# A change to a kernel

A Trainium2 kernel in Tile for eight cores. Each change is traced through the code before it is run; then its result is given, and at the end why.

## The inputs

From the reference program:

~~~python
D_MODEL = 1024
BATCH = 1
SEQ = 1024
DEPTH = 1
D_MIX = D_MODEL
D_HGRN = D_MIX // 2
D_CONV = D_MIX - D_HGRN
HGRN_HEAD_DIM = 128
HGRN_HEADS = D_HGRN // HGRN_HEAD_DIM
CHUNK = 64
CONV_WIDTH = 31
CONV_PAD = CONV_WIDTH // 2
N_IN = 5 * D_HGRN + 2 * D_CONV
PEER_HEADS = 8
PEER_KEYS = 128
PEER_EXPERTS = PEER_KEYS * PEER_KEYS
PEER_TOPK = 16
PEER_DKEY = 256
PEER_HALF = PEER_DKEY // 2
PEER_BLOCK = 128
EPS = 1e-6
kernel_name = 'hgrn2_conformer_peer_hybrid_encoder'
_drawn_inputs = setup_float32
def setup_float32(seed: int = 0) -> dict:
    key = jax.random.key(0)
    ks = jax.random.split(key, 24)
    nrm = jax.random.normal
    f32 = jnp.float32
    Dm = D_MODEL
    return {
        'x': nrm(ks[0], (BATCH, SEQ, Dm), f32),
        'c': nrm(ks[1], (BATCH, Dm), f32),
        'ada_w': nrm(ks[2], (DEPTH, Dm, 6 * Dm), f32) * (0.5 * Dm ** -0.5),
        'ada_b': nrm(ks[3], (DEPTH, 6 * Dm), f32) * 0.02,
        'norm_mix_g': 1.0 + 0.05 * nrm(ks[4], (DEPTH, Dm), f32),
        'w_in': nrm(ks[5], (DEPTH, Dm, N_IN), f32) * Dm ** -0.5,
        'lb_gamma_fwd': 0.1 * nrm(ks[6], (DEPTH + 1, D_HGRN), f32),
        'lb_gamma_bwd': 0.1 * nrm(ks[7], (DEPTH + 1, D_HGRN), f32),
        'hgrn_norm_g': 1.0 + 0.05 * nrm(ks[8], (DEPTH, D_HGRN), f32),
        'conv_w': nrm(ks[9], (DEPTH, CONV_WIDTH, D_CONV), f32) * CONV_WIDTH ** -0.5,
        'conv_b': 0.02 * nrm(ks[10], (DEPTH, D_CONV), f32),
        'conv_ln_g': 1.0 + 0.05 * nrm(ks[11], (DEPTH, D_CONV), f32),
        'conv_ln_b': 0.02 * nrm(ks[12], (DEPTH, D_CONV), f32),
        'w_out': nrm(ks[13], (DEPTH, D_MIX, Dm), f32) * D_MIX ** -0.5,
        'norm_ffn_g': 1.0 + 0.05 * nrm(ks[14], (DEPTH, Dm), f32),
        'peer_wq': nrm(ks[15], (DEPTH, Dm, PEER_HEADS * PEER_DKEY), f32) * Dm ** -0.5,
        'peer_keys1': nrm(ks[16], (DEPTH, PEER_KEYS, PEER_HALF), f32) * PEER_HALF ** -0.5,
        'peer_keys2': nrm(ks[17], (DEPTH, PEER_KEYS, PEER_HALF), f32) * PEER_HALF ** -0.5,
        'peer_u': nrm(ks[18], (DEPTH, PEER_EXPERTS, Dm), f32) * Dm ** -0.5,
        'peer_v': nrm(ks[19], (DEPTH, PEER_EXPERTS, Dm), f32),
        'final_ada_w': nrm(ks[20], (Dm, 2 * Dm), f32) * (0.5 * Dm ** -0.5),
        'final_ada_b': 0.02 * nrm(ks[21], (2 * Dm,), f32),
        'final_norm_g': 1.0 + 0.05 * nrm(ks[22], (Dm,), f32),
    }
def setup_float32(seed=0):
    import zlib
    import numpy as np
    out = dict(_drawn_inputs(seed))
    spreads = {}
    factors = {'norm_mix_g': 2.798,
     'lb_gamma_fwd': 8.0,
     'lb_gamma_bwd': 8.0,
     'hgrn_norm_g': 3.813,
     'conv_b': 16.163,
     'conv_ln_g': 11.946,
     'conv_ln_b': 29.683,
     'norm_ffn_g': 3.073}
    for name, (base, spread) in spreads.items():
        noise = np.random.default_rng([zlib.crc32(name.encode()), seed]).standard_normal(out[name].shape)
        drawn = base * np.exp(spread * noise) if base else spread * noise
        out[name] = __import__('jax').numpy.asarray(drawn.astype(out[name].dtype))
    for name, factor in factors.items():
        out[name] = (out[name] * factor).astype(out[name].dtype)
    return out
def setup_inputs():
    return {k: jnp.asarray(v).astype(jnp.bfloat16) for k, v in setup_float32(0).items()}
~~~

## The kernel

This version passes the check below. Parts that the changes do not touch are left out, as marked.

~~~python
import numpy as np
import ml_dtypes
import concourse.bass as bass
import concourse.tile as tile
from concourse import mybir
from concourse.kernels.custom_comms.mesh import tile_mesh_einops_device
F32 = mybir.dt.float32
BF = mybir.dt.bfloat16
I32 = mybir.dt.int32
ALU = mybir.AluOpType
ACT = mybir.ActivationFunctionType
AX = mybir.AxisListType
# ... lines 13 to 15 left out
EPS = 1e-6
# ... lines 17 to 27 left out
def kernel(tc, ins, outs):
# ... lines 29 to 73 left out
    with es:
# ... lines 75 to 79 left out
        def pt(name):
            return psT.tile([128, 1024], BF, tag="t", name=name)
        def pf2(name):
            return psA.tile([128, 2048], BF, tag="f", name=name, bufs=1)
# ... lines 84 to 91 left out
        nc.vector.memset(epsb[:], EPS)
# ... lines 93 to 105 left out
        fp = front.enter_context(tc.sbuf_pool(name="front", bufs=1))
        fp2 = front.enter_context(tc.sbuf_pool(name="front2", bufs=2))
        def rsqrt(dst, src):
            n, w = src.shape
            nc.gpsimd.tensor_scalar(dst, src, EPS, None, ALU.add)
            nc.gpsimd.tensor_tensor(dst, dst, mhalf[0:n, 0:w], ALU.pow)
        def rsqrt_dve(dst, src):
            n, w = src.shape
            v, y, u = [fp.tile([128, 8], F32, name="nt", tag=f"nt{j}")[0:n, 0:w] for j in range(3)]
            nc.vector.tensor_scalar(v, src, EPS, None, ALU.add)
            nc.vector.tensor_scalar(u.bitcast(I32), v.bitcast(I32), 1, None, ALU.logical_shift_right)
            nc.vector.tensor_scalar(y.bitcast(I32), u.bitcast(I32), -1.0, float(0x5f3759df), ALU.mult, ALU.add)
            for it in range(3):
                nc.vector.tensor_mul(u, y, y)
                nc.vector.tensor_mul(u, u, v)
                nc.vector.tensor_scalar(u, u, -0.5, 1.5, ALU.mult, ALU.add)
                nc.vector.tensor_mul(dst if it == 2 else y, y, u)
        def rsqrt_act(dst, src):
            n = src.shape[0]
            nc.scalar.activation(dst, src, ACT.Ln, bias=epsb[0:n])
            nc.scalar.activation(dst, dst, ACT.Exp, scale=-0.5)
# ... lines 127 to 143 left out
        fadaw = fp.tile([128, 8, 256], BF, name="fadaw", tag="h3")
# ... lines 145 to 151 left out
        for i in range(8):
            if i >= 4:
                late.append(i)
                continue
# ... lines 156 to 180 left out
        tp = pf2("tpv")
# ... lines 182 to 197 left out
        tp = pf2("tpa")
# ... lines 199 to 211 left out
        def square(i):
            acc = ssx[i // 2][:, i % 2:i % 2 + 1]
            if i in (2, 3):
                nc.vector.tensor_tensor_reduce(junk2[:], xs[:, i, :], xs[:, i, :], 1.0 / D, 0.0, ALU.mult, ALU.add, acc)
            else:
                nc.scalar.activation(junk[:], xs[:, i, :], ACT.Square, scale=1.0 / 32, accum_out=acc)
# ... lines 218 to 220 left out
        def xtr(i):
            tp = pt("tpx")
# ... lines 223 to 231 left out
        def build_dg(m, a, b):
            W, n = slice(a, b), b - a
            nc.gpsimd.affine_select(out=dgs[m // 2][:, m % 2, W, :],
                                    in_=cwv[:, m, W].unsqueeze(2).broadcast_to([128, n, 128]),
# ... lines 236 to 254 left out
        nc.vector.tensor_copy(keys[0:1, :, 0:1], ssx[0][0:1, 0:1].unsqueeze(1).broadcast_to([1, 2, 1]))
# ... lines 256 to 262 left out
        tp = pf2("tpc")
# ... lines 264 to 266 left out
        tpv = pt("tpv")
# ... lines 268 to 279 left out
        A1 = fp.tile([128, 8], F32, name="A1")
        nc.vector.scalar_tensor_tensor(A1[:], modC[:, 8:16], 1.0, col[:, 0:8], ALU.add, ALU.mult)
        wgc = persist.tile([128, 8, 1536], BF, name="wgc", tag="wgc")
        nc.vector.tensor_copy(wgc[0:1, 0, 0:1], A1[0:1, 0:1])
# ... lines 284 to 286 left out
        nc.vector.tensor_copy(cmask[0:1, 0:1], A1[0:1, 0:1])
        nc.sync.dma_start(out=cmask[:], in_=cm_d[:, :])
        un0 = persist.tile([128, 4, 1024], BF, name="un0", tag="ws")
        nc.vector.tensor_copy(un0[0:1, 0, 0:1], A1[0:1, 0:1])
        nc.sync.dma_start(out=un0[:], in_=ins["peer_u"][0][0:512, :].rearrange("(c p) d -> p c d", p=128))
        B1 = modC[:, 0:8]
        B1b = fp.tile([128, 8], BF, name="B1b")
        nc.vector.tensor_copy(B1b[:], B1)
        for j in range(2, 4):
            if j == 3:
                build_dg(0, 0, 10)
            rsqrt(rsx[j][:], ssx[j][:])
        xevac(0, tps[0], nc.vector.tensor_copy)
        xevac(1, tps[1], nc.vector.tensor_copy)
        tps = [xtr(2), xtr(3)]
        xscale(4)
        lbd = fp.tile([128, 4], F32, name="lbd")
        lb = fp.tile([128, 1], F32, name="lb")
        omlb = fp.tile([128, 1], F32, name="omlb")
        nomlb = fp.tile([128, 1], F32, name="nomlb")
        nc.vector.tensor_sub(lbd[:, 0:1], col[:, 8:9], col[:, 9:10])
        nc.vector.tensor_sub(lbd[:, 1:2], col[:, 10:11], col[:, 11:12])
        nc.vector.tensor_sub(lbd[:, 2:3], lbd[:, 1:2], lbd[:, 0:1])
        nc.vector.scalar_tensor_tensor(lbd[:, 3:4], lbd[:, 2:3], flags[:, 0:1], lbd[:, 0:1], ALU.mult, ALU.add)
        nc.scalar.activation(lb[:], lbd[:, 3:4], ACT.Sigmoid)
        nc.scalar.activation(omlb[:], lbd[:, 3:4], ACT.Sigmoid, scale=-1.0)
        xevac(2, tps[0], nc.scalar.copy)
        xevac(3, tps[1], nc.scalar.copy)
        warm(3, smask[:])
        tps = [xtr(4), xtr(5)]
        xscale(6)
        wz = fp.tile([128, 8, 128], BF, name="wz", tag="bba")
        wqs = fp.tile([128, 8, 128], BF, name="wqs", tag="bbb")
        for k in range(8):
            nc.vector.tensor_scalar(wz[:, k, :], wh[:, 1, k, :], A1[:, k:k + 1], None, ALU.mult)
        xevac(4, tps[0], nc.scalar.copy)
        xevac(5, tps[1], nc.vector.tensor_copy)
        pzs = {}
        def zproj(hf):
# ... lines 326 to 333 stand in the diff
        nc.vector.tensor_scalar(nomlb[:], omlb[:], -1.0, None, ALU.mult)
        wv = fp.tile([128, 8, 128], BF, name="wv", tag="c1")
        bz = fp.tile([128, 4], F32, name="bz")
        ps = pa("pb1")
        for j in range(2):
            for k in range(8):
                nc.tensor.matmul(ps[:, j:j + 1], lhsT=wh[:, j, k, :], rhs=B1b[:, k:k + 1], start=(k == 0), stop=(k == 7))
        nc.vector.tensor_copy(bz[:, 0:2], ps[:, 0:2])
        nc.vector.tensor_scalar(bz[:, 2:4], ps[:, 0:2], 0.5, None, ALU.mult)
        sso = fp.tile([128, 4], F32, name="sso")
        nc.gpsimd.memset(sso[:], 1.0)
        hoT = fp.tile([128, 8, 160], BF, name="hoT")
        ab = fp.tile([128, 2, 8, 2], F32, name="ab")
        for j, v in enumerate((A1[:], B1)):
            for e in range(2):
                nc.gpsimd.tensor_scalar(ab[:, j, :, e], v, flags[:, 1 + e:2 + e], None, ALU.mult)
        for k in range(8):
            nc.gpsimd.tensor_scalar(wv[:, k, :], wh[:, 2, k, :], A1[:, k:k + 1], None, ALU.mult)
        HS = [slice(0, 512), slice(512, 1024)]
        g1bc = fp.tile([128, 1024], BF, name="g1bc")
        g1d = fp.tile([128, 8, 128], BF, name="g1d", tag="abc")
        g1p = []
        def spread(hf):
            ps = pa("pbc")
            for kk in range(4):
                nc.tensor.matmul(ps[:, kk * 128:(kk + 1) * 128], lhsT=ones[:], rhs=g1d[:, hf * 4 + kk, :], start=True, stop=True)
            g1p.append(ps)
        def sso_squares():
            nc.scalar.activation(junk[:], xo[:], ACT.Square, scale=1.0 / 32, accum_out=sso[:, 0:1])
            nc.scalar.activation(junk[0:32, :], xh[:], ACT.Square, scale=1.0 / 32, accum_out=sso[0:32, 1:2])
            rsqrt(sso[:, 2:4], sso[:, 0:2])
        sg = fp.tile([128, 1024], F32, name="sg", tag="h1")
        qz = fp.tile([128, 1024], F32, name="qz", tag="h3")
        kf = fp.tile([128, 1024], BF, name="kf", tag="r5")
        logf = fp.tile([128, 1024], F32, name="logf", tag="h2")
        for hf in range(2):
            if hf == 1:
                sso_squares()
                zproj(1)
            nc.scalar.activation(sg[:, HS[hf]], pzs[hf][:], ACT.Sigmoid, bias=bz[:, 1:2])
            nc.vector.tensor_scalar(kf[:, HS[hf]], sg[:, HS[hf]], nomlb[:], omlb[:], ALU.mult, ALU.add)
            if hf == 0:
                nc.vector.tensor_tensor(g1d[:], ident[:].unsqueeze(1).broadcast_to([128, 8, 128]),
                                        modC[:, 16:24].unsqueeze(2).broadcast_to([128, 8, 128]), ALU.mult)
                for k in range(8):
                    nc.vector.tensor_scalar(wqs[:, k, :], wh[:, 0, k, :], A1[:, k:k + 1], None, ALU.mult)
        nc.scalar.preload_act_table_set("natural_log_exp_and_others")
        for hf in range(2):
            nc.scalar.activation(logf[:, HS[hf]], sg[:, HS[hf]], ACT.Ln, scale=omlb[:], bias=lb[:])
        for b in range(2):
            spread(b)
            nc.scalar.copy(g1bc[:, HS[b]], g1p[b][:])
        bvt = fp.tile([128, 128], BF, name="bvt")
        ps = pa("pb2")
        for k in range(8):
            nc.tensor.matmul(ps[:, 0:128], lhsT=B1b[:, k:k + 1].broadcast_to([128, 128]), rhs=wh[:, 2, k, :],
# ... lines 390 to 393 left out
        xnh = fp.tile([32, 1024], BF, name="xnh", tag="r2")
# ... lines 395 to 408 left out
        def scan_b(hf):
            nc.vector.tensor_tensor_scan(bb[:, HS[hf]], smask[:], logf[:, HS[hf]], 0.0, ALU.mult, ALU.add)
# ... lines 411 to 416 left out
        def queries_act(hf, ps):
            nc.scalar.activation(qz[:, HS[hf]], ps[:], ACT.Tanh, scale=0.5, bias=bz[:, 2:3])
            nc.scalar.activation(qh[:, HS[hf]], ps[:], ACT.Identity, scale=0.5, bias=bz[:, 2:3])
        def queries_mul(hf):
            nc.vector.scalar_tensor_tensor(qf[:, HS[hf]], qz[:, HS[hf]], 1.0, qh[:, HS[hf]], ALU.add, ALU.mult)
# ... lines 422 to 438 left out
        def mk_bl(hf, eng):
            eng.tensor_tensor(bl[:, N8[hf], :], b3[:, N8[hf], 63:64].broadcast_to([128, 8, 64]), b3[:, N8[hf], :], ALU.subtract)
        def mk_bm(hf, eng):
            eng.tensor_tensor(bm[:, N8[hf], :], b3[:, N8[hf], :], b3[:, N8[hf], 31:32].broadcast_to([128, 8, 64]), ALU.subtract)
        def exp_state(hf):
            nc.scalar.activation(e4[:, HS[hf]], blf[:, HS[hf]], ACT.Exp)
            nc.scalar.activation(an[hf][:], b3[:, N8[hf], 63], ACT.Exp)
        def exp_1(hf):
            nc.scalar.activation(e1[:, HS[hf]], bmf[:, HS[hf]], ACT.Exp)
        def exp_2(hf):
            nc.scalar.activation(e2[:, HS[hf]], bmf[:, HS[hf]], ACT.Exp, scale=-1.0)
        def exp_3(hf):
            nc.scalar.activation(e3[:, HS[hf]], bb[:, HS[hf]], ACT.Exp)
        def mk_ku(hf):
            nc.vector.tensor_mul(ku[:, HS[hf]], kf[:, HS[hf]], e4[:, HS[hf]])
        def tr_ku(hf):
            tp = pt("tku")
# ... lines 456 to 462 left out
        def mk_abc(hf):
            nc.gpsimd.tensor_copy(abc[:, :, 1:8], an[hf][:, 1:8].unsqueeze(1).broadcast_to([128, 128, 7]))
# ... lines 465 to 472 left out
        def scan_s(hf, pu):
            if hf == 1:
                nc.vector.scalar_tensor_tensor(pu[:, :, 0], Sb0[:].rearrange("p (d n) -> p d n", n=8)[:, :, 7], an[1][:, 0:1],
                                               pu[:, :, 0], ALU.mult, ALU.add)
            nc.vector.tensor_tensor_scan((Sb0, Sb1)[hf][:], abc[:].rearrange("p d n -> p (d n)"),
                                         pu[:].rearrange("p d n -> p (d n)"), 0.0, ALU.mult, ALU.add)
        def mk_rel(hf):
            H, N = HS[hf], N8[hf]
            nc.vector.tensor_mul(qr[:, H], qf[:, H], e1[:, H])
# ... lines 482 to 484 left out
        def mk_qe(hf):
            nc.vector.tensor_mul(qe[:, HS[hf]], qf[:, HS[hf]], e3[:, HS[hf]])
# ... lines 487 to 495 left out
        def scores_mask(hf, ps):
            nc.vector.copy_predicated(sT[:, hf * 4:(hf + 1) * 4, :], cmask[:].unsqueeze(1).broadcast_to([128, 4, 128]), ps[:].rearrange("p (i t) -> p i t", i=4))
        def outputs(hf, eng):
            ps = pa("po")
            for i in range(4):
                t = hf * 4 + i
                nc.tensor.matmul(ps[:, i * 128:(i + 1) * 128], lhsT=vv[:, t, :], rhs=sT[:, t, :], start=True, stop=False)
                for j in range(0 if t else 1, 2):
                    n = 2 * t + j
                    nc.tensor.matmul(ps[:, i * 128 + j * 64:i * 128 + (j + 1) * 64], lhsT=SbS[(n - 1) // 8][:, :, (n - 1) % 8],
# ... lines 506 to 513 left out
        cyb = fp.tile([128, 4, 128], BF, name="cyb")
        def gate_mm(ps, ms):
            for m in ms:
                for k in range(8):
                    nc.tensor.matmul(ps[:, m * 128:(m + 1) * 128], lhsT=wg[:, k, m * 128:(m + 1) * 128],
                                     rhs=hoT[:, k, 16:144], start=(k == 0), stop=(k == 7))
        def gate_act(ps):
            nc.scalar.activation(gs[:], ps[:].rearrange("p (m t) -> p m t", m=4), ACT.Tanh, scale=0.5)
        def gate_mul(ps):
            nc.vector.scalar_tensor_tensor(sgate[:], gs[:], 1.0, ps[:].rearrange("p (m t) -> p m t", m=4), ALU.add, ALU.mult)
        def conv_in_mm(m):
            pz = pa("pca")
            for k in range(8):
                nc.tensor.matmul(pz[:, 160:320], lhsT=wc[:, k, 512 + m * 128:512 + (m + 1) * 128],
                                 rhs=hoT[:, k, :], start=(k == 0), stop=(k == 7))
            for k in range(8):
                nc.tensor.matmul(pz[:, 0:160], lhsT=wc[:, k, m * 128:(m + 1) * 128],
                                 rhs=hoT[:, k, :], start=(k == 0), stop=(k == 7))
            return pz
        def conv_in_mul(m, pz):
            csg = fp2.tile([128, 160], F32, name="csg")
            nc.scalar.activation(csg[:], pz[:, 160:320], ACT.Tanh, scale=0.5)
            nc.vector.scalar_tensor_tensor(hc[m][:], csg[:], 1.0, pz[:, 0:160], ALU.add, ALU.mult)
        def conv(m):
            pc = pa("pcv")
            for w in range(31):
                nc.tensor.matmul(pc[:, 0:128], lhsT=dgs[m // 2][:, m % 2, w, :], rhs=hc[m][:, w + 1:w + 129],
                                 start=(w == 0), stop=(w == 30))
            nc.scalar.activation(cyb[:, m, :], pc[:, 0:128], ACT.Identity, bias=col2[:, 20 + m:21 + m])
            nc.scalar.activation(cy[:, m, :], pc[:, 0:128], ACT.Identity, bias=col2[:, 20 + m:21 + m])
        pv0 = values(0)
        scan_b(0)
        mk_bl(0, nc.vector)
        scan_b(1)
        exp_state(0)
# ... lines 549 to 581 stand in the diff
        nc.gpsimd.memset(zz[:, 1, :, 0:32], 0.0)
        nc.gpsimd.memset(zz[:, 2, :, 0:32], 0.0)
# ... lines 584 to 593 stand in the diff
        mk_rel(0)
        mk_qe(0)
        mk_abc(1)
        pv1 = values(1)
        exp_1(1)
        exp_2(1)
        exp_3(1)
        queries_mul(1)
        mk_rel(1)
        vcopy(1, pv1)
        tp1 = tr_ku(1)
        cp_ku(1, tp1)
        ps0 = scores_mm(0)
        scores_mask(0, ps0)
        pz0 = conv_in_mm(0)
        pu1 = updates(1)
        ps1 = scores_mm(1)
        mk_qe(1)
        scores_mask(1, ps1)
        scan_s(1, pu1)
        conv_in_mul(0, pz0)
        osend = fp.tile([128, 8, 128], BF, name="osend", tag="r5")
        outputs(0, nc.scalar.copy)
        pz1 = conv_in_mm(1)
        conv_in_mul(1, pz1)
        pg = pa("pg")
        gate_mm(pg, range(4))
        gate_act(pg)
        outputs(1, nc.vector.tensor_copy)
        pz2 = conv_in_mm(2)
        build_dg(2, 0, 16)
        build_dg(2, 16, 31)
        build_dg(3, 0, 16)
        wo = persist.tile([128, 8, 1024], BF, name="wo", tag="w16", bufs=3)
        for a in range(2):
            nc.sync.dma_start(out=wo[:, a * 4:(a + 1) * 4, :], in_=w_out[a * 512:(a + 1) * 512, :].rearrange("(k p) c -> p k c", p=128))
        orecv = fp.tile([128, 8, 128], BF, name="orecv", tag="r2")
# ... lines 631 to 633 left out
        def u_transpose(c, act):
            un = un0[:, c, :] if c < 4 else un1[:, c - 4, :]
            tp = pt("tu")
            for k in range(8):
                nc.tensor.transpose(tp[:, k * 128:(k + 1) * 128], un[:, k * 128:(k + 1) * 128], ident[:])
            eng = nc.scalar.copy if act else nc.vector.tensor_copy
            eng(uT[:, c, :, :], tp[:].rearrange("p (k t) -> p k t", k=8))
        col2 = fp.tile([128, 32], F32, name="col2")
        tp = pt("tpc")
        nc.tensor.transpose(tp[:, 0:32], vec2[:], ident[0:32, 0:32])
        conv_in_mul(2, pz2)
        gate_mul(pg)
        nc.vector.tensor_copy(col2[:], tp[:, 0:32])
        for k in (4, 5):
            nc.vector.tensor_mul(wo[:, k, :], wo[:, k, :], g1bc[:])
        fng = persist.tile([128, 8], F32, name="fng")
        nc.vector.tensor_copy(fng[:], col2[:, 8:16])
        hng = fp.tile([128, 4], F32, name="hng")
        nc.vector.tensor_scalar(hng[:], col2[:, 16:20], 0.5, None, ALU.mult)
        hgb = fp.tile([128, 8], F32, name="hgb")
        nc.vector.tensor_scalar(hgb[:], col2[:, 24:32], 0.5, None, ALU.mult)
        A2 = fp.tile([128, 8], F32, name="A2")
        nc.vector.scalar_tensor_tensor(A2[:], modC[:, 32:40], 1.0, col2[:, 0:8], ALU.add, ALU.mult)
        pz3 = conv_in_mm(3)
        conv_in_mul(3, pz3)
        conv(0)
        for k in range(4):
            nc.gpsimd.tensor_tensor(wo[:, k, :], wo[:, k, :], g1bc[:], ALU.mult)
        of = fp.tile([128, 4, 128], F32, name="of", tag="h1")
        osq = fp.tile([128, 4, 128], BF, name="osq", tag="r1")
        oT = fp.tile([128, 8, 128], BF, name="oT", tag="e1")
        ol = fp.tile([128, 512], F32, name="ol", tag="h2")
        for m in range(4):
            nc.vector.tensor_add(of[:, m, :], orecv[:, m, :], orecv[:, 4 + m, ::-1])
        wqt = [persist.tile([128, 8, 1024], BF, name=f"wq{j}", tag="w16", bufs=3) for j in range(2)]
        un1 = persist.tile([128, 12, 1024], BF, name="un1", tag="wgc")
        def load_wq(j):
            nc.vector.tensor_copy(wqt[j][0:1, 0, 0:1], of[0:1, 0, 0:1])
            nc.sync.dma_start(out=wqt[j][:], in_=wq[:, j * 1024:(j + 1) * 1024].rearrange("(k p) c -> p k c", p=128))
# ... lines 673 to 680 stand in the diff
        nc.tensor.matmul(pon[:], lhsT=ones[:], rhs=osq[:].rearrange("p m t -> p (m t)"), start=True, stop=True)
        nc.scalar.preload_act_table_set("natural_log_exp_and_others")
        rsqrt_act(ol[:], pon[:])
        for m in range(4):
            nc.vector.scalar_tensor_tensor(of[:, m, :], of[:, m, :], hng[:, m:m + 1], sgate[:, m, :], ALU.mult, ALU.mult)
        for k in (6, 7):
            nc.vector.tensor_mul(wo[:, k, :], wo[:, k, :], g1bc[:])
        conv(2)
        nc.vector.tensor_mul(oT[:, 0:4, :], of[:], ol[:].rearrange("p (m t) -> p m t", m=4))
        for j in range(2):
            tp = pt("tpk")
            nc.tensor.transpose(tp[:, 0:128], keys[:, j, :], ident[:])
            nc.vector.tensor_copy(keysT[:, j, :], tp[:, 0:128])
        conv(3)
        load_wq(1)
        load_un1(1)
        pm = pa("pmu")
        for m in range(4):
            nc.tensor.matmul(pm[:, 0:128], lhsT=ones[:], rhs=cyb[:, m, :], start=(m == 0), stop=(m == 3))
        pmix = [pa("pmix0"), pa("pmix1")]
        for hf in range(2):
            nc.tensor.matmul(pmix[hf][:], lhsT=ident[:], rhs=xo[:, HS[hf]], start=True, stop=False)
        cd = fp.tile([128, 4, 128], F32, name="cd", tag="r3")
        nc.vector.scalar_tensor_tensor(cd[:], pm[:, 0:128].unsqueeze(1).broadcast_to([128, 4, 128]), -1.0 / 512, cy[:],
                                       ALU.mult, ALU.add)
        csq = fp.tile([128, 4, 128], BF, name="csq", tag="r5")
        nc.scalar.activation(csq[:], cd[:], ACT.Square, scale=512.0 ** -0.5)
        u_transpose(0, 0)
        pv2 = pa("pvar")
        for m in range(4):
            nc.tensor.matmul(pv2[:, 0:128], lhsT=ones[:], rhs=csq[:, m, :], start=(m == 0), stop=(m == 3))
        crs = fp.tile([128, 128], F32, name="crs")
        rsqrt_act(crs[:], pv2[:, 0:128])
        nc.scalar.preload_act_table_set("exp_and_others")
        for hf in range(2):
            for k in range(4):
                nc.tensor.matmul(pmix[hf][:], lhsT=oT[:, k, :], rhs=wo[:, k, HS[hf]], start=False, stop=False)
        nc.vector.tensor_tensor(cd[:], cd[:], crs[:].unsqueeze(1).broadcast_to([128, 4, 128]), ALU.mult)
        cs = fp.tile([128, 4, 128], F32, name="cs", tag="e2")
        for m in range(4):
            nc.scalar.activation(cs[:, m, :], cd[:, m, :], ACT.Tanh, scale=hgb[:, m:m + 1], bias=hgb[:, 4 + m:5 + m])
        cl = fp.tile([128, 4, 128], F32, name="cl", tag="c1")
        for m in range(4):
            nc.vector.tensor_scalar(cl[:, m, :], cd[:, m, :], hgb[:, m:m + 1], hgb[:, 4 + m:5 + m], ALU.mult, ALU.add)
        for a in range(2):
            M = slice(2 * a, 2 * a + 2)
# ... lines 727 to 742 stand in the diff
        th2 = [pt("th2a"), pt("th2b")]
        for k in range(8):
            nc.tensor.transpose(th2[k // 4][:, k % 4 * 128:(k % 4 + 1) * 128], hnb[k // 4][:, k % 4 * 128:(k % 4 + 1) * 128], ident[:])
        for k in range(4):
            nc.vector.tensor_scalar(hn2T[0][:, k, :], th2[0][:, k * 128:(k + 1) * 128], A2[:, k:k + 1], modC[:, 24 + k:25 + k], ALU.mult, ALU.add)
            nc.scalar.activation(hn2T[1][:, k, :], th2[1][:, k * 128:(k + 1) * 128], ACT.Identity, scale=A2[:, 4 + k:5 + k],
                                 bias=modC[:, 28 + k:29 + k])
# ... lines 750 to 756 stand in the diff
        for hf in range(2):
            tile_mesh_einops_device(tc, hall[:, hf], hn2T[hf][:], repeat="R p k t -> S p R k t", replica_groups=RG)
        qa = tc.manual_schedule(engines={PE, SCA})
        qa.__enter__()
        skey = persist.tile([128, 16, 128], F32, name="skey", tag="ws")
        def queries(m4):
            ps = pa("pqy")
            for j in range(4):
                m = m4 * 4 + j
                for k in range(8):
                    nc.tensor.matmul(ps[:, j * 128:(j + 1) * 128], lhsT=wqt[m // 8][:, k, (m % 8) * 128:(m % 8 + 1) * 128],
                                     rhs=hn2T[k // 4][:, k % 4, :], start=(k == 0), stop=(k == 7))
            qTb = fp2.tile([128, 512], BF, name="qTb")
            nc.scalar.copy(qTb[:], ps[:])
            return qTb
        def key_scores(m4, qTb):
            ps2 = pa("psy")
            for j in range(4):
                m = m4 * 4 + j
                nc.tensor.matmul(ps2[:, j * 128:(j + 1) * 128], lhsT=qTb[:, j * 128:(j + 1) * 128],
                                 rhs=keysT[:, m % 2, :], start=True, stop=True)
            nc.vector.scalar_tensor_tensor(
                skey[:, m4 * 4:(m4 + 1) * 4, :].bitcast(I32), ps2[:].rearrange("p (j n) -> p j n", j=4).bitcast(I32),
                -128, iotai[:].unsqueeze(1).broadcast_to([128, 4, 128]), ALU.bitwise_and, ALU.bitwise_or)
        qTb = queries(0)
        for m4 in range(1, 4):
            qn = queries(m4)
            key_scores(m4 - 1, qTb)
            qTb = qn
        key_scores(3, qTb)
        vts = []
        nc.gpsimd.tensor_copy(sel[0:1, 0, 0:1], hall[0:1, 1, 0, 0, 0:1])
        nc.sync.dma_start(out=sel[:], in_=sel_d[:, :, :])
        for a in range(2):
# ... lines 791 to 807 left out
        r2 = rng[:].rearrange("p (h s) -> p h s", s=2)
        rs = pp.tile([128, 8], F32, name="rs")
        nc.vector.tensor_add(rs[:], r2[:, :, 0], r2[:, :, 1])
# ... lines 811 to 816 left out
        nc.vector.tensor_tensor(dif[:], tops[:], tops[:, :, 15:16].broadcast_to([128, 16, 16]), ALU.subtract)
        qi = pp.tile([128, 16, 16], I32, name="qi")
        nc.vector.tensor_tensor(dif[:].rearrange("p (h s) j -> p h (s j)", s=2),
                                dif[:].rearrange("p (h s) j -> p h (s j)", s=2),
                                ri[:].unsqueeze(2).broadcast_to([128, 8, 32]), ALU.mult)
        nc.vector.tensor_scalar(qi[:], dif[:], BASEQ / 2, None, ALU.add)
# ... lines 823 to 828 left out
        for h in range(8):
            cand = pp2.tile([128, 16, 16], I32, name="cand", tag="oa")
            nc.gpsimd.tensor_tensor(cand[:], pk[:, 2 * h, :].unsqueeze(2).broadcast_to([128, 16, 16]),
                                    pk[:, 2 * h + 1, :].unsqueeze(1).broadcast_to([128, 16, 16]), ALU.add)
# ... lines 833 to 845 left out
        nc.vector.tensor_tensor(sc[:], slq[:], slq[:, :, 0:1].broadcast_to([128, 8, 16]), ALU.subtract)
        nc.vector.tensor_tensor(sc[:], sc[:], rs[:].unsqueeze(2).broadcast_to([128, 8, 16]), ALU.mult)
        slT = pp.tile([128, 3, 128], BF, name="slT")
        ex = pp.tile([128, 8, 16], F32, name="ex")
        def routing_end():
# ... lines 851 to 855 left out
            nc.vector.tensor_tensor(slots[:, 2, :, :], ex[:], zr[:].unsqueeze(2).broadcast_to([128, 8, 16]), ALU.mult)
            nc.vector.tensor_copy(slots[:, 0, :, :], sl1[:])
            nc.vector.tensor_copy(slots[:, 1, :, :], sl2[:])
            tp = pt("tsl")
# ... lines 860 to 867 left out
        def w_build(step):
# ... lines 869 to 873 left out
            def bc16(j):
                return slT[:, j, tt0:tt0 + 16].unsqueeze(1).broadcast_to([128, 128, 16])
# ... lines 876 to 892 left out
        def spread_all(dst, src):
            dg = pp2.tile([128, 8, 128], BF, name="dg8", tag="oa")
            nc.vector.tensor_tensor(dg[:], ident[:].unsqueeze(1).broadcast_to([128, 8, 128]),
                                    src.unsqueeze(2).broadcast_to([128, 8, 128]), ALU.mult)
# ... lines 897 to 902 left out
        nc.vector.scalar_tensor_tensor(gfc[:], modC[:, 56:64], 1.0, fng[:], ALU.add, ALU.mult)
        for hf in range(2):
            for c in range(16):
                if hf == 0 and c < 6:
                    u_transpose(c + 10, 1)
                ps = pa("pact")
                for k in range(8):
                    nc.tensor.matmul(ps[:], lhsT=uT[:, c, k, :],
                                     rhs=hall[:, k // 4, hf * 4:(hf + 1) * 4, k % 4, :], start=(k == 0), stop=(k == 7))
                nc.scalar.activation(Ag[:, c, :, hf * 4:(hf + 1) * 4, :],
                                     ps[:].rearrange("p (R q t) -> p q R t", R=4, q=8), ACT.Gelu)
                if hf == 0 and c == 10:
                    nc.scalar.activation(ex[:], sc[:], ACT.Exp)
                if hf == 0 and c == 12:
                    routing_end()
                if hf == 0 and c in (13, 14, 15):
                    spread_all(*((g2bc, modC[:, 40:48]), (gfbc, gfc[:]), (fshbc, modC[:, 48:56]))[c - 13])
                step = 16 * hf + c - 15
                if 0 <= step < 16 and step % 2 == 0:
                    w_build(step // 2)
        qa.__exit__(None, None, None)
        groups = [(0, 4), (4, 7), (7, 8)]
        ss3 = pp.tile([128, 4], F32, name="ss3")
        ym = tc.manual_schedule(engines={PE, SCA})
        ym.__enter__()
        outv = out[0].rearrange("(r p) d -> p r d", p=128)
        pfins = {}
        def group_start(g):
            rows = slice(groups[g][0] * 16, groups[g][1] * 16)
            np_ = rows.stop - rows.start
            if g % 2:
                pfin = [psT.tile([128, 512], F32, tag="t", name=f"pfin{j}") for j in range(2)]
            else:
                pfb = psA.tile([128, 2, 512], F32, tag="f", name="pfin", bufs=1)
                pfin = [pfb[:, 0, :], pfb[:, 1, :]]
            pfins[g] = pfin
# ... lines 939 to 945 stand in the diff
            for c0, c1 in ((0, 8), (8, 14), (14, 16)) if q == 0 else ((0, 16),):
# ... lines 947 to 952 stand in the diff
                                     rhs=vts[c // 8][:, c % 8, HS[hf]], start=(c == 0), stop=(c == 15))
                nc.vector.tensor_mul(ysend[:, HS[hf]], ps[:], g2bc[:, HS[hf]])
            yrecv = pp2.tile([128, 1024], BF, name="yrecv", tag="ob")
            tile_mesh_einops_device(tc, yrecv[:], ysend[:], rearrange="R (S a) d -> S (R a) d", replica_groups=RG)
            return yrecv
        def reduce(q, yrecv):
            if q == 7:
                return reduce_last(yrecv)
            g = [i for i, (a, b) in enumerate(groups) if a <= q < b][0]
            rows = slice(groups[g][0] * 16, groups[g][1] * 16)
            np_ = rows.stop - rows.start
            if q == groups[g][0]:
                group_start(g)
            pfin = pfins[g]
            for hf in range(2):
                nc.tensor.matmul(pfin[hf][0:np_, :], lhsT=sel[:, q, rows], rhs=yrecv[:, HS[hf]],
                                 start=False, stop=(q == groups[g][1] - 1))
            if q < groups[g][1] - 1:
                return
            zj = pp.tile([128, 1024], BF, name="zj", tag="irep")
            zo = pp2.tile([128, 1024], BF, name="zo")
            for hf in range(2):
                nc.scalar.activation(zj[0:np_, HS[hf]], pfin[hf][0:np_, :], ACT.Square, scale=1.0 / 32, accum_out=ss3[0:np_, hf:hf + 1])
            nc.vector.tensor_add(ss3[0:np_, 2:3], ss3[0:np_, 0:1], ss3[0:np_, 1:2])
            if g == 0:
                nc.scalar.preload_act_table_set("natural_log_exp_and_others")
            rsqrt_act(ss3[0:np_, 3:4], ss3[0:np_, 2:3])
            for hf in range(2):
                z1 = pp2.tile([128, 512], F32, name="z1", tag="tz")
                nc.vector.scalar_tensor_tensor(z1[0:np_, :], pfin[hf][0:np_, :], ss3[0:np_, 3:4], gfbc[0:np_, HS[hf]], ALU.mult, ALU.mult)
                nc.vector.tensor_add(zo[0:np_, HS[hf]], z1[0:np_, :], fshbc[0:np_, HS[hf]])
            oall = persist.tile([128, 8, 1024], BF, name="oall", tag="w16", bufs=3)
            tile_mesh_einops_device(tc, oall[0:np_], zo[0:np_, :], repeat="R p d -> S p R d", replica_groups=RG)
            nc.sync.dma_start(out=outv[rows, :, :], in_=oall[0:np_])
# ... lines 987 to 991 left out
        def last_gains():
            g8 = pp.tile([128, 2, 8], BF, name="g8")
            nc.vector.tensor_copy(g8[:, 0, :], gfc[:])
            nc.vector.tensor_copy(g8[:, 1, :], modC[:, 48:56])
            g8T = pp.tile([8, 2, 128], BF, name="g8T")
            for j in range(2):
                tp = pt("tg8")
                nc.tensor.transpose(tp[0:8, 0:128], g8[:, j, :], ident[:])
                nc.vector.tensor_copy(g8T[:, j, :], tp[0:8, 0:128])
            ps = pa("pgf")
            for j in range(2):
                nc.tensor.matmul(ps[:, j * 128:(j + 1) * 128], lhsT=finc[0:8, 17, :], rhs=g8T[:, j, :], start=True, stop=True)
            nc.vector.tensor_copy(gfs[:], ps[:, 0:256].rearrange("p (j c) -> p j c", j=2))
        def last_start():
            pfl = psA.tile([128, 2, 512], F32, tag="f", name="pfl", bufs=1)
            for n, h in enumerate((h2h, h2l)):
                for j in range(8):
                    nc.tensor.matmul(pfl[:, 0, 0:128], lhsT=finc[:, 8 + j, :], rhs=h[:, j * 128:(j + 1) * 128],
                                     start=(n == 0 and j == 0), stop=False)
            pfins[2] = pfl
        def reduce_last(yrecv):
            pfl = pfins[2]
            fin_ps = pfl[:, 0, 0:128]
            for j in range(8):
                nc.tensor.matmul(fin_ps, lhsT=finc[:, j, :], rhs=yrecv[:, j * 128:(j + 1) * 128], start=False, stop=(j == 7))
            zj = pp.tile([128, 128], BF, name="zj", tag="irep")
            ssl = pp.tile([128, 2], F32, name="ssl")
            nc.scalar.activation(zj[:], fin_ps, ACT.Square, scale=1.0 / 32, accum_out=ssl[:, 0:1])
            nc.tensor.matmul(pfl[:, 1, 0:1], lhsT=G2[:], rhs=ssl[:, 0:1], start=True, stop=True)
            rsqrt_act(ssl[:, 1:2], pfl[:, 1, 0:1])
            zl = pp2.tile([128, 128], F32, name="zl", tag="tmp")
            zo = pp2.tile([128, 128], BF, name="zo", tag="zo")
            nc.vector.scalar_tensor_tensor(zl[:], fin_ps, ssl[:, 1:2], gfs[:, 0, :], ALU.mult, ALU.mult)
            nc.vector.tensor_add(zo[:], zl[:], gfs[:, 1, :])
            oall = persist.tile([128, 8, 128], BF, name="oall", tag="w16", bufs=3)
            tile_mesh_einops_device(tc, oall[:], zo[:], repeat="R p d -> S p R d", replica_groups=RG)
            nc.sync.dma_start(out=out[0].rearrange("(r t) d -> r (t d)", r=8)[:, 112 * D:].rearrange("r (p c) -> p r c", p=128),
# ... lines 1029 to 1040 stand in the diff
~~~

## The check

Each version is built for the chip and then run in the instruction-level simulator with its race detector on. The run must end, and the outputs must be finite and agree with the reference within bounds. A version can fail by a data race, a semaphore race, a deadlock, NaN or inf, wrong values, a read of memory that it has not written, or a refusal by the build. The simulator fills memory that was never written with NaN and refuses most reads of bytes that still belong to an earlier tile. Tile gives a tile its slot at its first write; tiles of one tag take their slots in the order in which the code first writes them, while other ready work may be reordered; a deadlock over slots is found when the kernel is built.

## Change 1, to the kernel above

~~~diff
--- before.py
+++ after.py
@@ -326,8 +326,8 @@
             ps = pzs[hf] = pa("pz")
             for k in range(8):
                 nc.tensor.matmul(ps[:], lhsT=wz[:, k, :], rhs=xT[:, hf * 4:hf * 4 + 4, k, :], start=(k == 0), stop=(k == 7))
+        zproj(0)
         tp6 = xtr(6)
-        zproj(0)
         tp7 = xtr(7)
         xevac(6, tp6, nc.vector.tensor_copy)
         xevac(7, tp7, nc.scalar.copy)
@@ -549,33 +549,17 @@
         mk_ku(0)
         mk_bm(0, nc.vector)
         vcopy(0, pv0)
+        nc.scalar.preload_act_table_set("exp_and_others")
         tpo = pt("tpo")
         for k in range(8):
             nc.tensor.transpose(tpo[:, k * 128:(k + 1) * 128], xnm[:, k * 128:(k + 1) * 128], ident[:])
-        tph = pt("tph")
+        tph = pf2("tph")
         for k in range(8):
             nc.tensor.transpose(tph[:, k * 32:(k + 1) * 32], xnh[:, k * 128:(k + 1) * 128], ident[0:32, 0:32])
         pq0 = queries_mm(0)
         tp0 = tr_ku(0)
         pq1 = queries_mm(1)
         cp_ku(0, tp0)
-        exp_1(0)
-        nc.scalar.preload_act_table_set("exp_and_others")
-        queries_act(0, pq0)
-        exp_2(0)
-        exp_3(0)
-        Sb0 = fp.tile([128, 1024], BF, name="Sb0", tag="r3")
-        Sb1 = fp.tile([128, 1024], BF, name="Sb1", tag="h3")
-        SbS = [s_[:].rearrange("p (d n) -> p d n", n=8) for s_ in (Sb0, Sb1)]
-        for k in range(8):
-            nc.vector.tensor_scalar(hoT[:, k, 16:144], tpo[:, k * 128:(k + 1) * 128], A1[:, k:k + 1], B1[:, k:k + 1], ALU.mult, ALU.add)
-        hal = fp.tile([128, 8, 32], F32, name="hal")
-        hal4 = hal[:].rearrange("p k (a b) -> p k a b", b=16)
-        abb = [ab[:, j].unsqueeze(3).broadcast_to([128, 8, 2, 16]) for j in range(2)]
-        nc.vector.tensor_tensor(hal4, tph[:, 0:256].rearrange("p (k a b) -> p k a b", k=8, b=16), abb[0], ALU.mult)
-        nc.vector.tensor_tensor(hoT[:].rearrange("p k (a b) -> p k a b", b=16)[:, :, 0::9, :], hal4, abb[1], ALU.add)
-        qf = fp.tile([128, 1024], BF, name="qf", tag="r2")
-        queries_mul(0)
         build_dg(0, 10, 31)
         nc.gpsimd.memset(abc[:, :, 0], 0.0)
         nc.gpsimd.memset(zz[:, 0, :, 32:64], 0.0)
@@ -584,10 +568,26 @@
         mk_abc(0)
         mk_bl(1, nc.gpsimd)
         mk_bm(1, nc.gpsimd)
+        exp_1(0)
+        queries_act(0, pq0)
+        exp_state(1)
+        exp_2(0)
+        exp_3(0)
+        Sb0 = fp.tile([128, 1024], BF, name="Sb0", tag="r3")
+        Sb1 = fp.tile([128, 1024], BF, name="Sb1", tag="h3")
+        SbS = [s_[:].rearrange("p (d n) -> p d n", n=8) for s_ in (Sb0, Sb1)]
+        hal = fp.tile([128, 8, 32], F32, name="hal")
+        hal4 = hal[:].rearrange("p k (a b) -> p k a b", b=16)
+        abb = [ab[:, j].unsqueeze(3).broadcast_to([128, 8, 2, 16]) for j in range(2)]
+        nc.vector.tensor_tensor(hal4, tph[:, 0:256].rearrange("p (k a b) -> p k a b", k=8, b=16), abb[0], ALU.mult)
+        nc.vector.tensor_tensor(hoT[:].rearrange("p k (a b) -> p k a b", b=16)[:, :, 0::9, :], hal4, abb[1], ALU.add)
+        for k in range(8):
+            nc.vector.tensor_scalar(hoT[:, k, 16:144], tpo[:, k * 128:(k + 1) * 128], A1[:, k:k + 1], B1[:, k:k + 1], ALU.mult, ALU.add)
+        qf = fp.tile([128, 1024], BF, name="qf", tag="r2")
+        queries_mul(0)
         build_dg(1, 0, 16)
         build_dg(1, 16, 31)
         pu0 = updates(0)
-        exp_state(1)
         queries_act(1, pq1)
         scan_s(0, pu0)
         mk_ku(1)
@@ -673,8 +673,9 @@
         def load_un1(b):
             nc.sync.dma_start(out=un1[:, 6 * b:6 * b + 6, :],
                               in_=ins["peer_u"][0][512 + 768 * b:1280 + 768 * b, :].rearrange("(c p) d -> p c d", p=128))
+        nc.vector.tensor_copy(un1[0:1, 0, 0:1], of[0:1, 0, 0:1])
+        load_un1(0)
         load_wq(0)
-        load_un1(0)
         nc.scalar.activation(osq[:], of[:], ACT.Square, scale=128.0 ** -0.5)
         conv(1)
         pon = pa("pon")
@@ -727,16 +728,21 @@
             nc.vector.scalar_tensor_tensor(oT[:, 4 + 2 * a:6 + 2 * a, :], cs[:, M, :], 1.0, cl[:, M, :], ALU.add, ALU.mult)
         nc.scalar.preload_act_table_set("natural_log_exp_and_others")
         for c in (1, 2):
-            u_transpose(c, c % 2)
+            u_transpose(c, 0)
         ss2 = fp.tile([128, 4], F32, name="ss2")
         junk = fp.tile([128, 1024], BF, name="junk", tag="r2")
         for hf in range(2):
-            for k in range(4, 8):
+            for k in (4, 5):
+                nc.tensor.matmul(pmix[hf][:], lhsT=oT[:, k, :], rhs=wo[:, k, HS[hf]], start=False, stop=False)
+        for hf in range(2):
+            for k in (6, 7):
                 nc.tensor.matmul(pmix[hf][:], lhsT=oT[:, k, :], rhs=wo[:, k, HS[hf]], start=False, stop=(k == 7))
             nc.scalar.activation(junk[:, HS[hf]], pmix[hf][:], ACT.Square, scale=1.0 / 32, accum_out=ss2[:, hf:hf + 1])
-        u_transpose(3, 0)
-        nc.vector.tensor_add(ss2[:, 2:3], ss2[:, 0:1], ss2[:, 1:2])
-        rsqrt_act(ss2[:, 3:4], ss2[:, 2:3])
+        nc.vector.tensor_scalar(ss2[:, 2:3], ss2[:, 0:1], EPS, None, ALU.add)
+        for c in (3, 4):
+            u_transpose(c, 0)
+        nc.scalar.activation(ss2[:, 3:4], ss2[:, 1:2], ACT.Ln, bias=ss2[:, 2:3])
+        nc.scalar.activation(ss2[:, 3:4], ss2[:, 3:4], ACT.Exp, scale=-0.5)
         hnb = [fp.tile([128, 512], BF, name=f"hnb{j}", tag=f"e{3 + j}") for j in range(2)]
         nc.vector.tensor_scalar(hnb[0][:], pmix[0][:], ss2[:, 3:4], None, ALU.mult)
         nc.scalar.activation(hnb[1][:], pmix[1][:], ACT.Copy, scale=ss2[:, 3:4])
@@ -750,7 +756,7 @@
         for hf in range(2):
             nc.vector.tensor_copy(h2h[:, HS[hf]], pmix[hf][:])
             nc.vector.tensor_sub(h2l[:, HS[hf]], pmix[hf][:], h2h[:, HS[hf]])
-        for c in range(4, 10):
+        for c in range(5, 10):
             u_transpose(c, 1)
         f0.__exit__(None, None, None)
         hall = persist.tile([128, 2, 8, 4, 128], BF, name="hall", tag="w16", bufs=3)
@@ -939,7 +945,7 @@
             for hf in range(2):
                 nc.tensor.matmul(pfin[hf][0:np_, :], lhsT=ident[:, rows], rhs=h2h[:, HS[hf]], start=True, stop=False)
                 nc.tensor.matmul(pfin[hf][0:np_, :], lhsT=ident[:, rows], rhs=h2l[:, HS[hf]], start=False, stop=False)
-        def expert_sum(q):
+        def expert_sum(q, between=None):
             wr = wrs[q // 2]
             t0 = (q % 2) * 16
             wv = wr.rearrange("p R c t -> p c R t")[:, :, :, t0:t0 + 16]
@@ -947,6 +953,8 @@
                 nc.vector.tensor_tensor(Ag[:, c0:c1, q, :, :], Ag[:, c0:c1, q, :, :], wv[:, c0:c1], ALU.mult)
             ysend = pp2.tile([128, 1024], BF, name="ysend", tag="oa")
             for hf in range(2):
+                if hf == 1 and between is not None:
+                    between()
                 ps = pa("py")
                 for c in range(16):
                     nc.tensor.matmul(ps[:], lhsT=Ag[:, c, q, :, :].rearrange("p R t -> p (R t)"),
@@ -1029,12 +1037,13 @@
                               in_=oall[:])
         yr = expert_sum(0)
         for q in range(1, 8):
+            if q == 7:
+                yr = expert_sum(q, lambda: (reduce(6, yr), last_start()))
+                continue
             yn = expert_sum(q)
             reduce(q - 1, yr)
             yr = yn
             if q == 1:
                 last_gains()
-            if q == 7:
-                last_start()
         reduce(7, yr)
         ym.__exit__(None, None, None)
~~~

### Trace

1. The hunks in order.
 - H1: `zproj(0)` now precedes `tp6 = xtr(6)`. Touches PE order, the `pz` tile and one `t` slot.
 - H2: the table preload rises. `tph` goes from `pt` (tag `t`) to `pf2` (tag `f`, bufs=1). `exp_1/2/3(0)`, `queries_act(0)`, the `hal`/`hoT` writes and `queries_mul(0)` sink below the GpSimd block. `exp_state(1)` rises above `exp_2(0)`, and the halo precedes the `hoT` body.
 - H3: a one-element DVE write into `un1` (tag `wgc`); `load_un1(0)` goes before `load_wq(0)`.
 - H4: `u_transpose(1)` evacuates on VectorE, and `u_transpose(4)` rises.
 - H5: the later range becomes 5..9.
 - H6/H7: `expert_sum` gets a `between` hook. For q=7 the hook runs `reduce(6, yr)` and `last_start()` between the two output halves.

2. H1: what does `zproj(0)` read? It reads `xT[:, 0:4, k, :]` and `wz`. `xevac(0..3)` stand earlier in the text, as does the `wz` loop ending at `wh[:, 1, k, :], A1[:, k:k + 1]`. `xtr(6)` adds no operand to it. Two `t` tiles (tp4, tp5) are evacuated by the two `xevac` lines before. The swap is only of PE work.

3. H2, `tph` in tag `f`. `[128, 2048]` BF is 4096 bytes, two banks. The transposes write columns k*32..k*32+31, k=0 at 0:32, k=4 at 128:160, k=7 at 224:256, all in the first bank. Each run is 32 elements, even and 4-byte aligned, so the Trainium skill's rule for 2-byte transposes into PSUM (pairs fill whole words) holds. The reader takes `tph[:, 0:256]`, exactly what was written.

4. Who else wants `f`? The earlier user `tpc` is read back before the A1 lines. The allocation in `updates` is left out; `pu` is indexed [128,128,8], so it could be a two-bank tile of that tag. Suppose it is: `pu0 = updates(0)` must wait for the `hal4` multiply. That multiply needs `tph` and `ab`. `ab` comes from early GpSimd work, `tph` from PE work before `queries_mm(0)`. Neither waits on `updates(0)`, so no cycle even in that case.

5. H2, tag `t`. Formerly tpo, tph, tku were live in that order; now tpo, tku. `tpo` is held longer, until the sunk `hoT` loop. Is another `t` tile wanted before that loop? `tr_ku(0)` takes one, released by `cp_ku(0, tp0)`. The next is `tr_ku(1)`, after the loop. The two `pfin` tiles of tag `t` in `group_start`, into which PE accumulates in turn before either is evacuated, show that at least two slots exist. Fits.

6. H2, the ACT order. It is `exp_1(0)`, `queries_act(0)`, `exp_state(1)`, `exp_2(0)`, `exp_3(0)`. Can ACT stall forever in `exp_state(1)`? It reads `blf` half 1, written by `mk_bl(1, nc.gpsimd)`. GpSimd before that runs `build_dg(0,10,31)`, memsets and `mk_abc(0)`. `mk_abc(0)` needs `an[0]` from `exp_state(0)`, which ACT issued long before. `mk_bl(1)` needs `scan_b(1)` on DVE, also earlier. `abc` shares a tag with `g1d`, whose readers are the `spread` matmuls, earlier on PE. No wait leads back to a later ACT instruction.

7. `exp_state(1)` writes `e4[:, 512:1024]` and `an[1]`. `mk_ku(0)` reads half 0 only; `mk_abc(1)`, `mk_ku(1)` and `scan_s(1)` come later in the text, so their source exists. The tags of the `e` tiles are left out and are not guessed at. `pq0` keeps its bank until `queries_act(0)`; only the `pq1` matmuls lie between on PE, and it was already live with `pq1` before.

8. Table sets. After the preload, ACT does Exp, Tanh, Identity and copies. The Trainium skill lists `exp_and_others` as holding exp and tanh with cheap functions as filler. `logf`'s Ln precedes it, and the next Ln (`rsqrt_act(ol...)`) follows its own `natural_log_exp_and_others` preload.

9. `hoT` coverage: `[:, :, 0::9, :]` of ten 16-blocks is 0:16 and 144:160; the body is 16:144. Disjoint, so reversing the two is harmless. `gate_mm` and `conv_in_mm` follow. `Sb1` shares `h3` with `qz`, but its first write is in `scan_s(1)`, after `queries_mul(1)`. `qf` (tag `r2`) is first written after the `xnh` transposes. `Sb0`, `SbS` are defined before `scan_s(0)`.

10. H3. `un1` takes the `wgc` slot at `nc.vector.tensor_copy(un1[0:1, 0, 0:1], of[0:1, 0, 0:1])`. `un1` is 12*1024 = 12288 elements, `wgc` 8*1536 = 12288, equal. If `wc` and `wg` are views of `wgc` (lines unseen), their last users are `conv_in_mm(3)` and `gate_mm`, both ahead. `conv_in_mul(3)` on DVE already waits for the former. The DMA overwrites the touched element afterwards, a tracked write after write. `load_wq(0)` keeps wo, wq0, wq1, hall in tag `w16` order.

11. H4, `u_transpose(4, 0)`: reads `un1[:, 0, :]`, covered by `load_un1(0)` (chunks 0..5). It writes `uT[:, 4]`. Coverage now is 0; 1, 2; 3, 4; 5..9; then `c + 10` for c=0..5, i.e. 10..15. None missing.

12. H4, `pmix`. Starts with `xo` at start=True, then k 0..3, then k 4,5 for both halves, then 6,7 with stop at 7. The two halves are separate `pa` tiles, so no `first_mm` clears the other. Every k occurs once. `wo` rows 6,7 are scaled before, and `oT[4:8]` is written in the `a` loop above.

13. H4, the norm. `ss2[:,2]` = ss0 + EPS; Ln takes `ss2[:,1]` + bias `ss2[:,2]`, which is ln(ss0+ss1+EPS). Exp with scale -0.5 gives the same rsqrt. The bias is an F32 [128,1] pointer, legal on ScalarE. DVE's add waits for the first Square only; the transposes of 3 and 4 stand after it and need nothing from Ln.

14. H6/H7. At q=6, `reduce(5)` runs, then `yr` is the q=6 receive. At q=7 the lambda reads `yr` while the assignment has not yet happened, so it is still that tile. `reduce(6)` ends group 1 (rows 64:112), whose `pfin` sits in tag `t`. `last_start()` takes tag `f`, whose prior `pfb` was read at q=3. Its first start=True is in that tile only, not the bank of `py`.

15. Could the cores block one another? PE does half 0, then waits for `yrecv` of q=6. Every core issued that send within `expert_sum(6)`, before entering q=7. The `zo` exchange now precedes the q=7 exchange identically on all cores. `yrecv` q=7 needs the `ob` slot of q=5, read in `reduce(5)`. `ysend` q=7 takes `oa`, freed by the q=5 send. `reduce(7)` afterwards finds `pfins[2]` set.

16. Weighing: no fault was found on the printed lines. The riskiest new access is `tph` in the single `f` slot, closed by the `hal4` multiply standing before `pu0 = updates(0)`; next is the late-bound `yr`, closed by its assignment following the call. Residual doubt lies in the unseen tags of the `e` tiles. The forecast is a pass.

Verdict before the run: it passes the check (chance of passing: 83 in 100).

### Result

The version passed the check.

## Why change 1 passed

A near version read memory that it had not written, or went out of bounds:

~~~text
concourse.bass_interp.WorkerFailure: Worker process crashed during simulation: 1 (exit code 1), 2 (exit code 1), 3 (exit code 1), 4 (exit code 1), 5 (exit code 1), 6 (exit code 1), 7 (exit code 1), 8 (exit code 1)
Worker 1 raised RuntimeError: Attempt to read data for sbuf tensor bl_587 (id: 92) accessed memory that's potentially conflicting with
- sg_520 (line 365, id: 79)
(The other workers' errors are in this exception's `raised`, and on stderr.)
~~~

From that version to this one:

~~~diff
--- before.py
+++ after.py
@@ -561,4 +561,12 @@
         pq1 = queries_mm(1)
         cp_ku(0, tp0)
+        build_dg(0, 10, 31)
+        nc.gpsimd.memset(abc[:, :, 0], 0.0)
+        nc.gpsimd.memset(zz[:, 0, :, 32:64], 0.0)
+        nc.gpsimd.memset(zz[:, 1, :, 0:32], 0.0)
+        nc.gpsimd.memset(zz[:, 2, :, 0:32], 0.0)
+        mk_abc(0)
+        mk_bl(1, nc.gpsimd)
+        mk_bm(1, nc.gpsimd)
         exp_1(0)
         queries_act(0, pq0)
@@ -578,12 +586,4 @@
         qf = fp.tile([128, 1024], BF, name="qf", tag="r2")
         queries_mul(0)
-        build_dg(0, 10, 31)
-        nc.gpsimd.memset(abc[:, :, 0], 0.0)
-        nc.gpsimd.memset(zz[:, 0, :, 32:64], 0.0)
-        nc.gpsimd.memset(zz[:, 1, :, 0:32], 0.0)
-        nc.gpsimd.memset(zz[:, 2, :, 0:32], 0.0)
-        mk_abc(0)
-        mk_bl(1, nc.gpsimd)
-        mk_bm(1, nc.gpsimd)
         build_dg(1, 0, 16)
         build_dg(1, 16, 31)
~~~

The easiest place to break is `exp_state(1)`, which change 1 raises above `exp_2(0)`. It runs `nc.scalar.activation(e4[:, HS[hf]], blf[:, HS[hf]], ACT.Exp)` and `nc.scalar.activation(an[hf][:], b3[:, N8[hf], 63], ACT.Exp)`. Half 1 of `bl` is written only by `mk_bl(1, nc.gpsimd)`.

The rule: a read needs a write ahead of it in the code, because Tile draws the dependency from the accesses traced so far. A write traced later gives the read nothing to wait for, and the simulator refuses most reads of bytes that an earlier tile still owns.

In this version the GpSimd block, ending in `mk_bl(1, nc.gpsimd)` and `mk_bm(1, nc.gpsimd)`, stands before `exp_1(0)`, so `exp_state(1)` follows its writer. The near version has the block after `queries_mul(0)`, below `exp_state(1)`. Its run refused a read of `bl_587` as conflicting with `sg_520`. The message names the tiles but not the instruction. Among the lines between the block's two places, only `exp_state(1)` reads `bl`, through `blf` and on half 1, so it is the reader. The tag of `bl` is left out; `sg` has tag `h1`.

The kernel before the change kept `exp_state(1)` after `pu0 = updates(0)`, below `mk_bl(1, nc.gpsimd)`. That order protected it.

On a chip. No chip run of this version is shown, and a pass in the simulator leaves that open.

The trace in hindsight. The forecast was right. Step 6 came nearest: it names `mk_bl(1, nc.gpsimd)` as the writer of `blf` half 1, but asks "Can ACT stall forever in `exp_state(1)`?" and closes a deadlock question. It never says outright that the write must precede the read in the code; step 1 only records that ACT lines and some VectorE lines "sink below the GpSimd block". Step 16 ranks `tph` as riskiest, while the near version failed on `bl`.

Two details are wrong, and neither decides the result. Step 7 says that only the `pq1` matmuls lie on PE between `pq0` and `queries_act(0)`, but `tp0 = tr_ku(0)` stands there too. Step 8's list of ACT functions after the preload omits the Square that writes `osq`, which runs before the next preload. Step 4 supposes a tag for `pu`, step 6 takes the tag of `abc`, and step 15 takes the `oa` and `ob` slot counts, all from left-out lines. The pass settles the doubt on the unseen `e` tags for this simulated run.

To carry over. When a change raises a consumer above other work in a Tile kernel, find the write of each slice it reads, here `bl` half 1 by `mk_bl(1, nc.gpsimd)`, and check that it still stands earlier in the code, even when it runs on another engine.
